# A change to a kernel

A Trainium2 kernel in Tile. Each change is traced through the code before it is run; then its result is given, and at the end why.

## The inputs

From the reference program:

~~~python
D_MODEL = 1024
BATCH = 1
SEQ = 2048
DEPTH = 1
CHUNK = 64
N_MIXERS = 4
EPS = 1e-6
GLA_HEADS = 4
GLA_DK = (D_MODEL // 2) // GLA_HEADS
GLA_DV = D_MODEL // GLA_HEADS
GLA_GATE_RANK = 16
GLA_TAU = 16.0
GLA_IN = 2 * GLA_HEADS * GLA_DK + 2 * GLA_HEADS * GLA_DV + GLA_GATE_RANK
POOL_WINDOWS = (2, 4, 8, 16)
POOL_GROUPS = len(POOL_WINDOWS)
POOL_GW = D_MODEL // POOL_GROUPS
SSD_DINNER = 2 * D_MODEL
SSD_HEADDIM = 64
SSD_HEADS = SSD_DINNER // SSD_HEADDIM
SSD_GROUPS = 4
SSD_HPG = SSD_HEADS // SSD_GROUPS
SSD_STATE = 128
SSD_CONV = 4
SSD_CONV_DIM = SSD_DINNER + 2 * SSD_GROUPS * SSD_STATE
SSD_IN = SSD_DINNER + SSD_CONV_DIM + SSD_HEADS
SB_HEADS = 16
SB_HEADDIM = D_MODEL // SB_HEADS
SB_QBLOCK = 128
FFN_DIM = 2816
FFN_CONV = 3
kernel_name = 'hybrid_chunk_causal_encoder'
~~~

The reference program's inputs, by name, type and shape:

~~~text
x: float32 [1, 2048, 1024]
mix_norm_w: float32 [1, 1024]
ffn_norm_w: float32 [1, 1024]
final_norm_w: float32 [1024]
gla_w_in: float32 [1, 1024, 3088]
gla_w_gate2: float32 [1, 16, 512]
gla_b_gate: float32 [1, 512]
gla_norm_w: float32 [1, 1024]
gla_w_out: float32 [1, 1024, 1024]
pool_w: float32 [0, 4, 256, 256]
pool_b: float32 [0, 4, 256]
pool_scale: float32 [0, 1024]
ssd_w_in: float32 [0, 1024, 5152]
ssd_conv_w: float32 [0, 4, 3072]
ssd_conv_b: float32 [0, 3072]
ssd_dt_bias: float32 [0, 32]
ssd_a_log: float32 [0, 32]
ssd_d: float32 [0, 32]
ssd_norm_w: float32 [0, 2048]
ssd_w_out: float32 [0, 2048, 1024]
sb_w_qkv: float32 [0, 1024, 3072]
sb_w_out: float32 [0, 1024, 1024]
ffn_w_up: float32 [1, 1024, 5632]
ffn_conv_w: float32 [1, 3, 5632]
ffn_conv_b: float32 [1, 5632]
ffn_w_down: float32 [1, 2816, 1024]
~~~

## The kernel

This version passes the check below. Lines that stand in the diff are not repeated here, as marked.

~~~python
# ... lines 1 to 3 stand in the diff
from concourse import mybir
from concourse.masks import make_identity
from concourse._compat import with_exitstack
F32 = mybir.dt.float32
F32R = mybir.dt.float32r
BF16 = mybir.dt.bfloat16
AF = mybir.ActivationFunctionType
ALU = mybir.AluOpType
P = 128
EPS = 1e-6
def f32(ap):
    return ap.bitcast(F32)
@with_exitstack
def hybrid_kernel(
    ctx: ExitStack,
    tc: tile.TileContext,
    x: bass.AP,
    mix_norm_w: bass.AP,
    ffn_norm_w: bass.AP,
    final_norm_w: bass.AP,
    w_in: bass.AP,
    w_gate2: bass.AP,
    b_gate: bass.AP,
    gla_norm_w: bass.AP,
    w_out: bass.AP,
    w_up: bass.AP,
    conv_w: bass.AP,
    conv_b: bass.AP,
    w_down: bass.AP,
    out: bass.AP,
):
    nc = tc.nc
    x = x[0]
    out = out[0]
    w_in, w_gate2, gla_norm_w, w_out = w_in[0], w_gate2[0], gla_norm_w[0], w_out[0]
    w_up, conv_w, conv_b, w_down = w_up[0], conv_w[0], conv_b[0], w_down[0]
    S, D = x.shape
    F = w_down.shape[0]
    H, DK, DV, RANK = 4, 128, 256, 16
    CH = 64
    T = 512
    NB = S // T
    NT = T // P
    KT = D // P
    NF = F // P
# ... lines 49 to 55 stand in the diff
    sp = ctx.enter_context(tc.tile_pool(name="sp", bufs=1))
    ps = ctx.enter_context(tc.tile_pool(name="ps", bufs=4, space=bass.MemoryType.PSUM))
    def mm_ps(name):
        return ps.tile([P, 512], F32, tag="mm", name=name, bufs=4)
    def aux_ps(name):
# ... lines 61 to 132 stand in the diff
            nc.vector.tensor_sub(lo, src, f32(hi))
# ... lines 134 to 158 stand in the diff
        nc.vector.tensor_scalar(var, ssq, 1.0 / n, EPS, op0=ALU.mult, op1=ALU.add)
        rstd = sp.tile([P, 1], F32, tag="rstd", name=f"rstd_{name}", bufs=4)
        nc.gpsimd.tensor_tensor(rstd, var, neghalf, op=ALU.pow)
        return rstd
    def norm_weight(w, name):
        nw = sp.tile([P, D], F32, tag="nw", name=f"nw_{name}", bufs=1)
        nc.sync.dma_start(nw, w.partition_broadcast(P))
        return nw
    def transpose_split(src, hi, lo, tt, name):
        for g in range(KT // 4):
            pt = aux_ps(f"pt_{name}_{g}")
            for j in range(4):
                kt = 4 * g + j
                nc.tensor.transpose(pt[:, j * P:(j + 1) * P], src[:, kt * P:(kt + 1) * P], ident)
# ... lines 173 to 377 stand in the diff
            t = sp.tile([P, 512], F32, tag="t2k", name=f"t_{n}", bufs=5)
            nc.scalar.activation(t, pu, AF.Identity, scale=cw[:, 2, c:c + 1], bias=cw[:, 3, c:c + 1])
            nc.gpsimd.tensor_copy(halo[:, c, :], u[:, T:T + 2])
            nc.vector.scalar_tensor_tensor(t, u[:, 0:T], cw[:, 0, c:c + 1], t, op0=ALU.mult, op1=ALU.add)
            nc.vector.scalar_tensor_tensor(t, u[:, 1:T + 1], cw[:, 1, c:c + 1], t, op0=ALU.mult, op1=ALU.add)
            if i == 0:
# ... lines 384 to 445 stand in the diff
    "ffn_w_up", "ffn_conv_w", "ffn_conv_b", "ffn_w_down",
]
_OUTS = [((1, 2048, 1024), "float32")]
def kernel(**inputs):
    import numpy as _np
    import concourse.bacc as _bacc
    import concourse.tile as _tile
    from concourse import mybir as _mybir
    from concourse.bass_utils import run_bass_kernel_spmd as _run
    nc = _bacc.Bacc("TRN2", target_bir_lowering=False, num_devices=1, dynamic_dma_scratch_size=1024)
    arrays, args = {}, []
    for name in _INS:
        a = _np.ascontiguousarray(inputs[name])
        arrays[f"in_{name}_dram"] = a
        args.append(nc.dram_tensor(f"in_{name}_dram", a.shape, _mybir.dt.from_np(a.dtype), kind="ExternalInput").ap())
    for i, (shape, dtype) in enumerate(_OUTS):
        dt = _mybir.dt.from_np(_np.dtype(dtype))
        args.append(nc.dram_tensor(f"out_{i}_dram", shape, dt, kind="ExternalOutput").ap())
    with _tile.TileContext(nc) as tc:
        hybrid_kernel(tc, *args)
    r = _run(nc, [arrays], core_ids=[0])
    got = tuple(r.results[0][f"out_{i}_dram"] for i in range(len(_OUTS)))
    return got[0]
~~~

## The check

Each version is built for the chip and then run in the instruction-level simulator with its race detector on. The run must end, and the outputs must be finite and agree with the reference within bounds. A version can fail by a data race, a semaphore race, a deadlock, NaN or inf, wrong values, a read of memory that it has not written, or a refusal by the build. The simulator fills memory that was never written with NaN and refuses most reads of bytes that still belong to an earlier tile. Tile gives a tile its slot at its first write; tiles of one tag take their slots in the order in which the code first writes them, while other ready work may be reordered; a deadlock over slots is found when the kernel is built.

## Change 1, to the kernel above

~~~diff
--- before.py
+++ after.py
@@ -1,3 +1,5 @@
+import heapq
+import itertools
 from contextlib import ExitStack
 import concourse.bass as bass
 import concourse.tile as tile
@@ -49,7 +51,15 @@
     NCH = T // CH
     QSCALE = float(DK) ** -0.5
     ITAU = 1.0 / 16.0
-    GRP = 4
+    GRP = 2
+    WB = 24
+    AB = 8
+    RB = 3
+    PACE = 1.8
+    WX = 1
+    DLY = 4.0
+    NLY = 5.5
+    TB1 = 8.0
     cst = ctx.enter_context(tc.tile_pool(name="cst", bufs=1))
     hp = ctx.enter_context(tc.tile_pool(name="hp", bufs=1))
     wp = ctx.enter_context(tc.tile_pool(name="wp", bufs=1))
@@ -61,72 +71,73 @@
         return ps.tile([P, 512], F32, tag="aux", name=name, bufs=4)
     ident = cst.tile([P, P], F32, name="ident")
     make_identity(nc, ident)
-    later_f = sp.tile([P, 512], F32, tag="t2k", name="later_f", bufs=5)
-    nc.gpsimd.memset(later_f[:, :P], 1.0)
-    nc.gpsimd.affine_select(
-        out=later_f[:, :P], in_=later_f[:, :P], compare_op=ALU.is_gt, fill=0.0,
-        base=0, pattern=[[-1, P]], channel_multiplier=1,
-    )
-    nc.gpsimd.memset(later_f[CH:P, 0:CH], 0.0)
-    later = cst.tile([P, P], F32R, name="later")
-    nc.vector.tensor_copy(later, later_f[:, :P])
-    IW = 2 * NCH - 2
-    ind_f = sp.tile([P, 512], F32, tag="t2k", name="ind_f", bufs=5)
-    nc.gpsimd.memset(ind_f[:, :IW], 0.0)
-    nc.gpsimd.memset(ind_f[0:CH, NCH - 2:NCH - 1], 1.0)
-    nc.gpsimd.memset(ind_f[CH:P, NCH - 1:NCH], 1.0)
-    inchunk = cst.tile([P, IW], F32R, name="inchunk")
-    nc.vector.tensor_copy(inchunk, ind_f[:, :IW])
     neghalf = cst.tile([P, 1], F32, name="neghalf")
     nc.gpsimd.memset(neghalf, -0.5)
-    w2raw = sp.tile([P, 512], F32, tag="t2k", name="w2raw", bufs=5)
-    for i in range(6):
-        nc.sync.dma_start(w2raw[i * RANK:(i + 1) * RANK, :], w_gate2)
-    for i in range(2):
-        nc.sync.dma_start(w2raw[96 + i:97 + i, :], b_gate)
-    w2s = cst.tile([P, 512], F32R, name="w2s")
-    nc.vector.tensor_copy(w2s[0:98, :], w2raw[0:98, :])
-    nc.vector.tensor_sub(w2s[64:96, :], w2raw[64:96, :], f32(w2s[64:96, :]))
-    nc.vector.tensor_sub(w2s[96:98, :], w2raw[96:98, :], f32(w2s[96:98, :]))
-    nc.vector.tensor_copy(w2s[96:97, :], w2raw[96:97, :])
-    GC = 2 * H * DK + 2 * H * DV
-    wgraw = cst.tile([P, KT, RANK], F32, name="wgraw")
-    nc.sync.dma_start(wgraw, w_in[:, GC:GC + RANK].rearrange("(kt p) c -> p kt c", p=P))
-    wghl = cst.tile([P, KT, 96], F32R, name="wghl")
-    wgh0 = cst.tile([P, KT, 96], F32R, name="wgh0")
-    nc.gpsimd.memset(f32(wgh0), 0.0)
-    for i in range(3):
-        nc.vector.tensor_copy(wghl[:, :, 32 * i:32 * i + 16], wgraw)
-        nc.vector.tensor_copy(wgh0[:, :, 32 * i:32 * i + 16], wgraw)
-        nc.vector.tensor_sub(
-            wghl[:, :, 32 * i + 16:32 * i + 32], wgraw, f32(wghl[:, :, 32 * i:32 * i + 16])
+    later = cst.tile([P, P], F32R, name="later")
+    IW = 2 * NCH - 2
+    inchunk = cst.tile([P, IW], F32R, name="inchunk")
+    def masks():
+        later_f = sp.tile([P, 512], F32, tag="t2k", name="later_f", bufs=5)
+        nc.gpsimd.memset(later_f[:, :P], 1.0)
+        nc.gpsimd.affine_select(
+            out=later_f[:, :P], in_=later_f[:, :P], compare_op=ALU.is_gt, fill=0.0,
+            base=0, pattern=[[-1, P]], channel_multiplier=1,
         )
+        nc.gpsimd.memset(later_f[CH:P, 0:CH], 0.0)
+        nc.vector.tensor_copy(later, later_f[:, :P])
+        ind_f = sp.tile([P, 512], F32, tag="t2k", name="ind_f", bufs=5)
+        nc.gpsimd.memset(ind_f[:, :IW], 0.0)
+        nc.gpsimd.memset(ind_f[0:CH, NCH - 2:NCH - 1], 1.0)
+        nc.gpsimd.memset(ind_f[CH:P, NCH - 1:NCH], 1.0)
+        nc.vector.tensor_copy(inchunk, ind_f[:, :IW])
     cw = cst.tile([P, 4, 2 * NF], F32, name="cw")
     nwT = cst.tile([P, KT], F32, name="nwT")
-    rows = sp.tile([P, 512], F32, tag="t2k", name="rows", bufs=5)
-    for k in range(3):
-        nc.sync.dma_start(rows[:2 * NF, k * P:(k + 1) * P], conv_w[k].rearrange("(f p) -> f p", p=P))
-    nc.sync.dma_start(rows[:2 * NF, 3 * P:4 * P], conv_b.rearrange("(f p) -> f p", p=P))
-    rows2 = sp.tile([P, 512], F32, tag="t2k", name="rows2", bufs=5)
-    nc.sync.dma_start(rows2[:KT, :P], gla_norm_w.rearrange("(f p) -> f p", p=P))
-    pt = aux_ps("pt_c")
-    for k in range(4):
-        nc.tensor.transpose(pt[:, k * 2 * NF:(k + 1) * 2 * NF], rows[:2 * NF, k * P:(k + 1) * P], ident[:2 * NF, :2 * NF])
-    nc.vector.tensor_copy(cw.rearrange("p a b -> p (a b)"), pt[:, :8 * NF])
-    pt = aux_ps("pt_n")
-    nc.tensor.transpose(pt[:, :KT], rows2[:KT, :P], ident[:KT, :KT])
-    nc.vector.tensor_copy(nwT, pt[:, :KT])
+    def vectors():
+        rows = sp.tile([P, 512], F32, tag="t2k", name="rows", bufs=5)
+        for k in range(3):
+            nc.sync.dma_start(rows[:2 * NF, k * P:(k + 1) * P], conv_w[k].rearrange("(f p) -> f p", p=P))
+        nc.sync.dma_start(rows[:2 * NF, 3 * P:4 * P], conv_b.rearrange("(f p) -> f p", p=P))
+        rows2 = sp.tile([P, 512], F32, tag="t2k", name="rows2", bufs=5)
+        nc.sync.dma_start(rows2[:KT, :P], gla_norm_w.rearrange("(f p) -> f p", p=P))
+        pt = aux_ps("pt_c")
+        for k in range(4):
+            nc.tensor.transpose(pt[:, k * 2 * NF:(k + 1) * 2 * NF], rows[:2 * NF, k * P:(k + 1) * P], ident[:2 * NF, :2 * NF])
+        nc.vector.tensor_copy(cw.rearrange("p a b -> p (a b)"), pt[:, :8 * NF])
+        pt = aux_ps("pt_n")
+        nc.tensor.transpose(pt[:, :KT], rows2[:KT, :P], ident[:KT, :KT])
+        nc.vector.tensor_copy(nwT, pt[:, :KT])
+    w2s = cst.tile([P, 512], F32R, name="w2s")
+    wghl = cst.tile([P, KT, 96], F32R, name="wghl")
+    def gate_weights():
+        w2raw = sp.tile([P, 512], F32, tag="t2k", name="w2raw", bufs=5)
+        for i in range(6):
+            nc.sync.dma_start(w2raw[i * RANK:(i + 1) * RANK, :], w_gate2)
+        for i in range(2):
+            nc.sync.dma_start(w2raw[96 + i:97 + i, :], b_gate)
+        nc.vector.tensor_copy(w2s[0:98, :], w2raw[0:98, :])
+        nc.vector.tensor_sub(w2s[64:96, :], w2raw[64:96, :], f32(w2s[64:96, :]))
+        nc.vector.tensor_sub(w2s[96:98, :], w2raw[96:98, :], f32(w2s[96:98, :]))
+        nc.vector.tensor_copy(w2s[96:97, :], w2raw[96:97, :])
+        GC = 2 * H * DK + 2 * H * DV
+        wgraw = cst.tile([P, KT, RANK], F32, name="wgraw")
+        nc.sync.dma_start(wgraw, w_in[:, GC:GC + RANK].rearrange("(kt p) c -> p kt c", p=P))
+        for i in range(3):
+            nc.vector.tensor_copy(wghl[:, :, 32 * i:32 * i + 16], wgraw)
+            nc.vector.tensor_sub(
+                wghl[:, :, 32 * i + 16:32 * i + 32], wgraw, f32(wghl[:, :, 32 * i:32 * i + 16])
+            )
     state = [cst.tile([P, DV], F32, name=f"state{h}") for h in range(H)]
-    for h in range(H):
-        nc.gpsimd.memset(state[h], 0.0)
     halo = cst.tile([P, 2 * NF, 2], F32, name="halo")
-    nc.gpsimd.memset(halo, 0.0)
     gstk = cst.tile([P, T], F32R, name="gstk")
-    nc.gpsimd.memset(f32(gstk[96:98, :]), 1.0)
     qhi = cst.tile([P, NT, 3 * CH], F32R, name="qhi")
     qlo = cst.tile([P, NT, 3 * CH], F32R, name="qlo")
-    nc.gpsimd.memset(f32(qhi[:, :, CH:2 * CH]), 0.0)
-    nc.gpsimd.memset(f32(qlo[:, :, CH:2 * CH]), 0.0)
+    def fills():
+        for h in range(H):
+            nc.gpsimd.memset(state[h], 0.0)
+        nc.gpsimd.memset(halo, 0.0)
+        nc.gpsimd.memset(f32(gstk[96:98, :]), 1.0)
+        nc.gpsimd.memset(f32(qhi[:, :, CH:2 * CH]), 0.0)
+        nc.gpsimd.memset(f32(qlo[:, :, CH:2 * CH]), 0.0)
     def split(hi, lo, src, scale=None):
         if scale is None:
             nc.scalar.copy(hi, src)
@@ -134,25 +145,58 @@
         else:
             nc.scalar.activation(hi, src, AF.Copy, scale=scale)
             nc.vector.scalar_tensor_tensor(lo, src, scale, f32(hi), op0=ALU.mult, op1=ALU.subtract)
-    def load_split(src, shape, name, scales=None):
-        raw = wp.tile([P, 1024], F32, tag="raw", name=f"raw_{name}", bufs=3)
-        n, m = shape
-        rv = raw[:, :n * m].rearrange("p (a b) -> p a b", b=m)
-        nc.sync.dma_start(rv, src)
-        step = max(1, 512 // m)
-        if n == 1:
-            step = 1
-        pieces = []
-        for i in range(0, n, step):
-            w = step * m
-            hi = wp.tile([P, 512], F32R, tag="w", name=f"wh_{name}_{i}", bufs=26)
-            lo = wp.tile([P, 512], F32R, tag="w", name=f"wl_{name}_{i}", bufs=26)
-            split(hi[:, :w], lo[:, :w], raw[:, i * m:i * m + w], None if scales is None else scales[i])
-            for j in range(step):
-                pieces.append((hi[:, j * m:(j + 1) * m], lo[:, j * m:(j + 1) * m]))
-        return pieces
-    def rstd_of(src, n, name):
-        junk = sp.tile([P, 1024], BF16, tag="junk", name=f"junk_{name}", bufs=1)
+    class Weights:
+        def __init__(self):
+            self.specs, self.raws, self.out = [], {}, {}
+            self.emitted, self.loaded, self.freed, self.credit = 0, 0, 0, 0.0
+            self.first, self.count = {}, {}
+        def add(self, key, loads):
+            self.first[key] = 2 * len(self.specs)
+            self.count[key] = 2 * len(loads)
+            for i, (ds, scales) in enumerate(loads):
+                self.specs.append((f"{key}_{i}", ds, scales))
+        def load(self):
+            if self.loaded < len(self.specs):
+                n, ds, _ = self.specs[self.loaded]
+                raw = wp.tile([P, 2, 512], F32, tag="raw", name=f"raw_{n}", bufs=RB)
+                for view, src in ds:
+                    nc.sync.dma_start(view(raw), src)
+                self.raws[self.loaded] = raw
+                self.loaded += 1
+        def emit(self):
+            i = self.emitted
+            n, _, scales = self.specs[i // 2]
+            while self.loaded <= i // 2:
+                self.load()
+            raw = self.raws[i // 2]
+            hi = wp.tile([P, 512], F32R, tag="w", name=f"wh_{n}_{i % 2}", bufs=WB)
+            lo = wp.tile([P, 512], F32R, tag="w", name=f"wl_{n}_{i % 2}", bufs=WB)
+            split(hi, lo, raw[:, i % 2, :], None if scales is None else scales[i % 2])
+            self.out[i] = (hi, lo)
+            self.emitted += 1
+            if i % 2 == 1:
+                del self.raws[i // 2]
+                while self.loaded < self.emitted // 2 + RB:
+                    if self.loaded >= len(self.specs):
+                        break
+                    self.load()
+        def get(self, key, j=None):
+            f, n = self.first[key], self.count[key]
+            j = n - 1 if j is None else j
+            while self.emitted <= f + j:
+                self.emit()
+            return self.out[f + j]
+        def free(self, n=1):
+            self.freed += n
+        def pace(self, us):
+            self.credit = min(self.credit + us / PACE, 1.5)
+            while self.credit >= 1 and self.emitted < 2 * len(self.specs) and 2 * (self.emitted - self.freed) + 2 + WX <= WB:
+                self.credit -= 1
+                self.emit()
+    W = Weights()
+    def rstd_of(src, n, name, junk=None):
+        if junk is None:
+            junk = sp.tile([P, 1024], BF16, tag="t2k", name=f"junk_{name}", bufs=5)
         ssq = sp.tile([P, 1], F32, tag="ssq", name=f"ssq_{name}", bufs=4)
         nc.scalar.activation(junk[:, :n], src, AF.Square, accum_out=ssq)
         var = sp.tile([P, 1], F32, tag="var", name=f"var_{name}", bufs=4)
@@ -173,205 +217,235 @@
             pv = pt.rearrange("p (a b) -> p a b", b=P)
             sl = (slice(None), slice(4 * g, 4 * g + 4), slice(tt * P, (tt + 1) * P))
             split(hi[sl], lo[sl], pv)
-    def mm3(ps_ap, pairs):
-        n = len(pairs)
+    seq = itertools.count()
+    clock = {"now": 0.0, "busy": False}
+    delayed = []
+    def later_do(us, fn):
+        heapq.heappush(delayed, (clock["now"] + us, next(seq), fn))
+        if us <= 0:
+            adv(0)
+    def adv(us):
+        clock["now"] += us
+        if clock["busy"]:
+            return
+        clock["busy"] = True
+        W.pace(us)
+        while delayed and delayed[0][0] <= clock["now"]:
+            heapq.heappop(delayed)[-1]()
+        clock["busy"] = False
+    def flush():
+        while delayed:
+            heapq.heappop(delayed)[-1]()
+    def mm3(ps_ap, n, pairs, used=None):
         for i, ((ah, al), (bh, bl)) in enumerate(pairs):
             nc.tensor.matmul(ps_ap, ah, bl, start=(i == 0), stop=False)
             nc.tensor.matmul(ps_ap, al, bh, start=False, stop=False)
             nc.tensor.matmul(ps_ap, ah, bh, start=False, stop=(i == n - 1))
-    delayed = []
-    def later_do(n, fn):
-        delayed.append([n, fn])
-    def tick():
-        for d in delayed:
-            d[0] -= 1
-        while delayed and delayed[0][0] <= 0:
-            delayed.pop(0)[1]()
-    def flush():
-        while delayed:
-            delayed.pop(0)[1]()
-    def phase_a(b):
-        hT = (
-            hp.tile([P, KT, T], F32R, tag="hTh", name=f"hTh_{b}"),
-            hp.tile([P, KT, T], F32R, tag="hTl", name=f"hTl_{b}"),
-        )
-        nw = norm_weight(mix_norm_w, f"mix{b}")
-        for tt in range(NT):
-            xt = sp.tile([P, D], F32, tag="x", name=f"x_{b}_{tt}", bufs=2)
-            nc.sync.dma_start(xt, x[b * T + tt * P:b * T + (tt + 1) * P, :])
-            rstd = rstd_of(xt, D, f"a{b}_{tt}")
-            nc.vector.scalar_tensor_tensor(xt, xt, rstd, nw, op0=ALU.mult, op1=ALU.mult)
-            transpose_split(xt, hT[0], hT[1], tt, f"a{b}_{tt}")
-        return hT
-    def phase_b(b, hT):
+            if used is not None:
+                used(i)
+            adv(3 * 0.216 * ps_ap.free_size() / 512)
+    def big(name):
+        return hp.tile([P, KT, T], F32R, tag="big", name=name, bufs=4)
+    def load_x(b, tt, tag="x"):
+        xt = sp.tile([P, D], F32, tag=tag, name=f"{tag}_{b}_{tt}", bufs=2 if tag == "x" else NT)
+        nc.sync.dma_start(xt, x[b * T + tt * P:b * T + (tt + 1) * P, :])
+        return xt
+    def phase_a(b, tt, hT, nw, xt, h, us):
+        rstd = rstd_of(xt, D, f"a{b}_{tt}", h if h is not xt else None)
+        nc.vector.scalar_tensor_tensor(h, xt, rstd, nw, op0=ALU.mult, op1=ALU.mult)
+        later_do(us, lambda: transpose_split(h, hT[0], hT[1], tt, f"a{b}_{tt}"))
+    gate = {}
+    def phase_b1(b, hT):
         pg = mm_ps(f"pg_{b}")
         for kt in range(KT):
             nc.tensor.matmul(pg[:96, :], wghl[:, kt, :], hT[0][:, kt, :], start=(kt == 0), stop=False)
-            nc.tensor.matmul(pg[:96, :], wgh0[:, kt, :], hT[1][:, kt, :], start=False, stop=(kt == KT - 1))
+            nc.tensor.matmul(pg[:96, :], wghl[:, kt, :], hT[1][:, kt, :], start=False, stop=(kt == KT - 1))
         nc.scalar.copy(gstk[0:96, :], pg[0:96, :])
         nc.vector.tensor_sub(gstk[32:64, :], pg[32:64, :], f32(gstk[32:64, :]))
-        pge = aux_ps(f"pge_{b}")
-        E = sp.tile([P, NT, H * DK], F32, tag="E", name=f"E_{b}")
+    def phase_b2(b, t0, t1, t2):
+        dec = sp.tile([P, H, NCH], F32, tag="dec", name=f"dec_{b}")
+        E2 = [sp.tile([P, 2, H * DK], F32, tag="x", name=f"E_{b}_{i}", bufs=2) for i in range(NT // 2)]
+        E = [E2[tt // 2][:, tt % 2, :] for tt in range(NT)]
+        es, pzs, L, pges = [], [], [], []
+        def softplus():
+            for tt in range(NT):
+                pz = aux_ps(f"pz_{b}_{tt}")
+                nc.tensor.matmul(pz, gstk[0:98, tt * P:(tt + 1) * P], w2s[0:98, :], start=True, stop=True)
+                e = sp.tile([P, 512], F32, tag="t2k", name=f"e_{b}_{tt}", bufs=5)
+                nc.scalar.activation(e, pz, AF.Abs)
+                nc.scalar.activation(e, e, AF.Exp, scale=-1.0)
+                es.append(e)
+                pzs.append(pz)
+            for tt in range(NT):
+                nc.scalar.activation(es[tt], es[tt], AF.Ln, bias=1.0)
+                nc.vector.scalar_tensor_tensor(es[tt], pzs[tt], 0.0, es[tt], op0=ALU.min, op1=ALU.subtract)
+            for tt in range(2):
+                halves(tt)
+        def halves(tt):
+            lh = hp.tile([P, T], F32R, tag="oa", name=f"lh_{b}_{tt}", bufs=AB)
+            ll = hp.tile([P, T], F32R, tag="oa", name=f"ll_{b}_{tt}", bufs=AB)
+            split(lh, ll, es[tt])
+            L.append((lh, ll))
+        def sums(tt):
+            if tt + 2 < NT:
+                halves(tt + 2)
+            pd = mm_ps(f"pd_{b}_{tt}")
+            for i in range(2):
+                nc.tensor.matmul(pd, later, L[tt][1 - i], start=(i == 0), stop=(i == 1))
+            if tt == 0:
+                pges.append(aux_ps(f"pge_{b}"))
+            ind = inchunk[:, NCH - 2 - 2 * tt:2 * NCH - 2 - 2 * tt]
+            for i in range(2):
+                nc.tensor.matmul(pges[0][:NCH, :], ind, L[tt][1 - i], start=(tt == 0 and i == 0), stop=(tt == NT - 1 and i == 1))
+            nc.scalar.activation(E[tt], pd, AF.Exp, scale=ITAU)
+        def ends():
+            dc = sp.tile([P, 512], F32, tag="t2k", name=f"dc_{b}", bufs=5)
+            nc.scalar.activation(dc[:NCH, :], pges[0][:NCH, :], AF.Exp, scale=ITAU)
+            later_do(1.5, lambda: decs(dc))
+        def decs(dc):
+            pt = aux_ps(f"pdec_{b}")
+            for h in range(H):
+                nc.tensor.transpose(pt[:, h * NCH:(h + 1) * NCH], dc[:NCH, h * DK:(h + 1) * DK], ident[:NCH, :NCH])
+            nc.vector.tensor_copy(dec.rearrange("p a b -> p (a b)"), pt[:, :H * NCH])
+            for r in gate["raw"]:
+                nc.scalar.activation(r, r, AF.Silu)
+            gate["open"] = True
+        later_do(t0, softplus)
         for tt in range(NT):
-            pz = mm_ps(f"pz_{b}_{tt}")
-            nc.tensor.matmul(pz, gstk[0:98, tt * P:(tt + 1) * P], w2s[0:98, :], start=True, stop=True)
-            e = sp.tile([P, 512], F32, tag="t2k", name=f"e_{b}_{tt}", bufs=5)
-            nc.scalar.activation(e, pz, AF.Abs)
-            nc.scalar.activation(e, e, AF.Exp, scale=-1.0)
-            nc.scalar.activation(e, e, AF.Ln, bias=1.0)
-            nc.vector.scalar_tensor_tensor(e, pz, 0.0, e, op0=ALU.min, op1=ALU.subtract)
-            lh = sp.tile([P, 512], F32R, tag="t2k", name=f"lh_{b}_{tt}", bufs=5)
-            ll = sp.tile([P, 512], F32R, tag="t2k", name=f"ll_{b}_{tt}", bufs=5)
-            split(lh, ll, e)
-            pd = mm_ps(f"pd_{b}_{tt}")
-            nc.tensor.matmul(pd, later, ll, start=True, stop=False)
-            nc.tensor.matmul(pd, later, lh, start=False, stop=True)
-            ind = inchunk[:, NCH - 2 - 2 * tt:2 * NCH - 2 - 2 * tt]
-            nc.tensor.matmul(pge[:NCH, :], ind, ll, start=(tt == 0), stop=False)
-            nc.tensor.matmul(pge[:NCH, :], ind, lh, start=False, stop=(tt == NT - 1))
-            nc.scalar.activation(E[:, tt, :], pd, AF.Exp, scale=ITAU)
-        dc = sp.tile([P, 512], F32, tag="t2k", name=f"dc_{b}", bufs=5)
-        nc.scalar.activation(dc[:NCH, :], pge[:NCH, :], AF.Exp, scale=ITAU)
-        pt = aux_ps(f"pdec_{b}")
-        for h in range(H):
-            nc.tensor.transpose(pt[:, h * NCH:(h + 1) * NCH], dc[:NCH, h * DK:(h + 1) * DK], ident[:NCH, :NCH])
-        dec = sp.tile([P, H, NCH], F32, tag="dec", name=f"dec_{b}")
-        nc.vector.tensor_copy(dec.rearrange("p a b -> p (a b)"), pt[:, :H * NCH])
+            later_do(t0 + t1 + t2 * tt, lambda tt=tt: sums(tt))
+        later_do(t0 + t1 + t2 * NT, ends)
         return E, dec
     wv = w_in.rearrange("(kt p) c -> p kt c", p=P)
     OQ, OK_, OV, OR = 0, H * DK, 2 * H * DK, 2 * H * DK + H * DV
-    def prep_r(b, h):
+    wov = w_out.rearrange("(vt p) c -> p vt c", p=P)
+    wuv = w_up.rearrange("(kt p) c -> p kt c", p=P)
+    def part(a, b, w):
+        return lambda raw: raw[:, :, a:b] if w is None else raw.rearrange("p a b -> p (a b)").rearrange("p (a b) -> p a b", b=w)[:, a:b, :]
+    def add_r(b, h):
         c = OR + h * DV
-        out_ = []
-        for g in range(2):
-            out_ += load_split(wv[:, 4 * g:4 * g + 4, c:c + DV], (4, DV), f"r{b}_{h}_{g}")
-        return out_
-    def prep_q(b, h):
-        c = OQ + h * DK
-        return load_split(wv[:, :, c:c + DK], (KT, DK), f"q{b}_{h}")
-    def prep_kv(b, h):
-        ck, cv = OK_ + h * DK, OV + h * DV
-        out_ = []
-        W = DK + DV
-        for g in range(KT // 2):
-            raw = wp.tile([P, 1024], F32, tag="raw", name=f"raw_kv{b}_{h}_{g}", bufs=3)
-            rv = raw[:, :2 * W].rearrange("p (a b) -> p a b", b=W)
-            nc.sync.dma_start(rv[:, :, 0:DK], wv[:, 2 * g:2 * g + 2, ck:ck + DK])
-            nc.sync.dma_start(rv[:, :, DK:W], wv[:, 2 * g:2 * g + 2, cv:cv + DV])
-            for j in range(2):
-                hi = wp.tile([P, 512], F32R, tag="w", name=f"wh_kv{b}_{h}_{g}_{j}", bufs=26)
-                lo = wp.tile([P, 512], F32R, tag="w", name=f"wl_kv{b}_{h}_{g}_{j}", bufs=26)
-                split(hi[:, :W], lo[:, :W], rv[:, j, :])
-                out_.append((hi[:, :W], lo[:, :W]))
-        return out_
-    def prep_wo(b, dh):
-        out_ = []
-        for g in range(KT // 2):
-            out_ += load_split(
-                w_out.rearrange("(vt p) c -> p vt c", p=P)[:, 2 * g:2 * g + 2, dh * 512:(dh + 1) * 512],
-                (2, 512), f"wo{b}_{dh}_{g}", scales=[nwT[:, 2 * g + j:2 * g + j + 1] for j in range(2)],
-            )
-        return out_
-    def comp_r(b, h, hT, w, rs):
-        for tt in range(NT):
-            pr = mm_ps(f"pr_{b}_{h}_{tt}")
-            mm3(pr[:, :DV], [((hT[0][:, kt, tt * P:(tt + 1) * P], hT[1][:, kt, tt * P:(tt + 1) * P]), w[kt]) for kt in range(KT)])
-            r = sp.tile([P, DV], F32, tag="rs", name=f"rs_{b}_{h}_{tt}", bufs=4)
+        W.add(f"r{b}_{h}", [([(part(0, 4, DV), wv[:, 4 * g:4 * g + 4, c:c + DV])], None) for g in range(KT // 4)])
+    def add_qkv(b, h):
+        cols = ((OQ + h * DK, 0, DK), (OK_ + h * DK, DK, 2 * DK), (OV + h * DV, 2 * DK, 2 * DK + DV))
+        W.add(f"q{b}_{h}", [
+            ([(part(o, e, None), wv[:, 2 * g:2 * g + 2, c:c + e - o]) for c, o, e in cols], None) for g in range(KT // 2)
+        ])
+    def add_o(b, dh):
+        W.add(f"o{b}_{dh}", [
+            (
+                [(part(0, 512, None), wov[:, 2 * g:2 * g + 2, dh * 512:(dh + 1) * 512])],
+                [nwT[:, 2 * g + j:2 * g + j + 1] for j in range(2)],
+            ) for g in range(KT // 2)
+        ])
+    def add_u(b, f):
+        W.add(f"u{b}_{f}", [([(part(0, KT, P), wuv[:, :, c * P:(c + 1) * P])], None) for c in (f, NF + f)])
+    def add_d(b, f):
+        W.add(f"d{b}_{f}", [([(part(0, 512, None), w_down[f * P:(f + 1) * P, :].rearrange("p (a c) -> p a c", a=2))], None)])
+    def w_r(b, h, kt):
+        hi, lo = W.get(f"r{b}_{h}", kt // 2)
+        o = (kt % 2) * DV
+        return hi[:, o:o + DV], lo[:, o:o + DV]
+    def w_q(b, h, kt, a, e):
+        hi, lo = W.get(f"q{b}_{h}", kt)
+        return hi[:, a:e], lo[:, a:e]
+    def w_u(b, f, i, kt):
+        hi, lo = W.get(f"u{b}_{f}", 2 * i + kt // 4)
+        o = (kt % 4) * P
+        return hi[:, o:o + P], lo[:, o:o + P]
+    def hs(hT, kt, sl):
+        return hT[0][:, kt, sl], hT[1][:, kt, sl]
+    def comp_r_tile(b, h, hT, tt, rs):
+        pr = mm_ps(f"pr_{b}_{h}_{tt}")
+        ts = slice(tt * P, (tt + 1) * P)
+        mm3(pr[:, :DV], KT, ((hs(hT, kt, ts), w_r(b, h, kt)) for kt in range(KT)), lambda i: W.free() if tt == NT - 1 and i % 2 == 1 else None)
+        r = sp.tile([P, DV], F32, tag="rs", name=f"rs_{b}_{h}_{tt}", bufs=4)
+        if not gate["open"]:
+            nc.scalar.copy(r, pr[:, :DV])
+            gate["raw"].append(r)
+        else:
             nc.scalar.activation(r, pr[:, :DV], AF.Silu)
-            rs.append(r)
-            tick()
-    def comp_q(b, h, hT, w):
+        rs.append(r)
+    def comp_q(b, h, hT):
         pq = mm_ps(f"pq_{b}_{h}")
-        mm3(pq, [(w[kt], (hT[0][:, kt, :], hT[1][:, kt, :])) for kt in range(KT)])
+        mm3(pq, KT, ((w_q(b, h, kt, 0, DK), hs(hT, kt, slice(0, T))) for kt in range(KT)))
         pv = pq.rearrange("p (a c s) -> p a c s", c=2, s=CH)
         for c in range(2):
             sl = (slice(None), slice(None), slice(2 * c * CH, (2 * c + 1) * CH))
             nc.scalar.activation(qhi[sl], pv[:, :, c, :], AF.Copy, scale=QSCALE)
             nc.vector.scalar_tensor_tensor(qlo[sl], pv[:, :, c, :], QSCALE, f32(qhi[sl]), op0=ALU.mult, op1=ALU.subtract)
-        tick()
-    def comp_kv(b, h, hT, w, E, dec, rs, oT):
+    def comp_kv(b, h, hT, E, dec, rs, oT):
         for tt in range(NT):
             n = f"{b}_{h}_{tt}"
             pp = mm_ps(f"pkv_{n}")
-            W = DK + DV
-            mm3(pp[:, :W], [((hT[0][:, kt, tt * P:(tt + 1) * P], hT[1][:, kt, tt * P:(tt + 1) * P]), w[kt]) for kt in range(KT)])
+            ts = slice(tt * P, (tt + 1) * P)
+            N = DK + DV
+            mm3(pp[:, :N], KT, ((hs(hT, kt, ts), w_q(b, h, kt, DK, 512)) for kt in range(KT)), lambda i, tt=tt: W.free() if tt == NT - 1 else None)
             kd = sp.tile([P, DK], F32, tag="kd", name=f"kd_{n}", bufs=2)
-            nc.vector.tensor_mul(kd, pp[:, :DK], E[:, tt, h * DK:(h + 1) * DK])
+            nc.vector.tensor_mul(kd, pp[:, :DK], E[tt][:, h * DK:(h + 1) * DK])
             kh = sp.tile([P, DK], F32R, tag="kh", name=f"kh_{n}", bufs=2)
             kl = sp.tile([P, DK], F32R, tag="kl", name=f"kl_{n}", bufs=2)
             split(kh, kl, kd)
             vh = sp.tile([P, DV], F32R, tag="vh", name=f"vh_{n}", bufs=2)
             vl = sp.tile([P, DV], F32R, tag="vl", name=f"vl_{n}", bufs=2)
-            split(vh, vl, pp[:, DK:W])
-            later_do(1, lambda tt=tt, n=n, kh=kh, kl=kl, vh=vh, vl=vl: scan_k(b, h, tt, n, kh, kl, vh, vl, dec, rs, oT))
-            tick()
+            split(vh, vl, pp[:, DK:N])
+            later_do(DLY, lambda tt=tt, n=n, kh=kh, kl=kl, vh=vh, vl=vl: scan_k(b, h, tt, n, kh, kl, vh, vl, dec, rs, oT))
     def scan_k(b, h, tt, n, kh, kl, vh, vl, dec, rs, oT):
         S_ = []
         for c in range(2):
             pk = aux_ps(f"pk_{n}_{c}")
             r = slice(c * CH, (c + 1) * CH)
-            mm3(pk[:, :DV], [((kh[r, :], kl[r, :]), (vh[r, :], vl[r, :]))])
+            mm3(pk[:, :DV], 1, [((kh[r, :], kl[r, :]), (vh[r, :], vl[r, :]))])
             ci = 2 * tt + c
             nc.vector.scalar_tensor_tensor(state[h], state[h], dec[:, h, ci:ci + 1], pk[:, :DV], op0=ALU.mult, op1=ALU.add)
             sh = sp.tile([P, DV], F32R, tag="sh", name=f"sh_{n}_{c}", bufs=3)
             sl = sp.tile([P, DV], F32R, tag="sl", name=f"sl_{n}_{c}", bufs=3)
             split(sh, sl, state[h])
             S_.append((sh, sl))
-        later_do(1, lambda: scan_o(b, h, tt, n, S_, rs, oT))
+        later_do(DLY, lambda: scan_o(b, h, tt, n, S_, rs, oT))
     def scan_o(b, h, tt, n, S_, rs, oT):
         po = aux_ps(f"po_{n}")
         pairs = [((qhi[:, tt, c * CH:c * CH + P], qlo[:, tt, c * CH:c * CH + P]), S_[c]) for c in range(2)]
-        mm3(po[:, :DV], pairs)
-        rstd = rstd_of(po[:, :DV], DV, f"o{n}")
+        mm3(po[:, :DV], 2, pairs)
         og = sp.tile([P, DV], F32, tag="og", name=f"og_{n}", bufs=2)
+        rstd = rstd_of(po[:, :DV], DV, f"o{n}", og)
         nc.vector.scalar_tensor_tensor(og, po[:, :DV], rstd, rs[tt], op0=ALU.mult, op1=ALU.mult)
-        later_do(1, lambda: scan_x(b, h, tt, n, og, oT))
+        later_do(DLY, lambda: scan_x(b, h, tt, n, og, oT))
     def scan_x(b, h, tt, n, og, oT):
         pt = aux_ps(f"px_{n}")
         for j in range(2):
             nc.tensor.transpose(pt[:, j * P:(j + 1) * P], og[:, j * P:(j + 1) * P], ident)
-        for j in range(2):
-            sl = (slice(None), slice(tt * P, (tt + 1) * P))
-            hi, lo = oT[2 * h + j]
-            split(hi[sl], lo[sl], pt[:, j * P:(j + 1) * P])
-    def phase_d(b, oT, wo):
-        h2T = (
-            hp.tile([P, KT, T], F32R, tag="hTh", name=f"h2Th_{b}"),
-            hp.tile([P, KT, T], F32R, tag="hTl", name=f"h2Tl_{b}"),
-        )
+        sl = (slice(None), slice(2 * h, 2 * h + 2), slice(tt * P, (tt + 1) * P))
+        split(oT[0][sl], oT[1][sl], pt[:, :DV].rearrange("p (a b) -> p a b", b=P))
+    def phase_d(b, oT):
+        h2T = (big(f"h2Th_{b}"), big(f"h2Tl_{b}"))
         nw = norm_weight(ffn_norm_w, f"ffn{b}")
         x1 = []
         for dh in range(2):
-            w = wo(dh)
             for tt in range(NT):
                 n = f"{b}_{dh}_{tt}"
                 if dh == 0:
-                    xt = sp.tile([P, D], F32, tag="x1", name=f"x1_{b}_{tt}", bufs=NT)
-                    nc.sync.dma_start(xt, x[b * T + tt * P:b * T + (tt + 1) * P, :])
-                    x1.append(xt)
+                    x1.append(load_x(b, tt, "x1") if b > 0 else x0[tt])
                 py = mm_ps(f"py_{n}")
-                mm3(py, [((oT[vt][0][:, tt * P:(tt + 1) * P], oT[vt][1][:, tt * P:(tt + 1) * P]), w[vt]) for vt in range(KT)])
+                ts = slice(tt * P, (tt + 1) * P)
+                mm3(py, KT, (((oT[0][:, vt, ts], oT[1][:, vt, ts]), W.get(f"o{b}_{dh}", vt)) for vt in range(KT)), lambda i, tt=tt: W.free() if tt == NT - 1 else None)
                 sl = slice(dh * 512, (dh + 1) * 512)
                 nc.vector.tensor_add(x1[tt][:, sl], x1[tt][:, sl], py)
                 if dh == 1:
-                    rstd = rstd_of(x1[tt], D, f"d{b}_{tt}")
                     h2 = sp.tile([P, D], F32, tag="x", name=f"h2_{b}_{tt}", bufs=2)
+                    rstd = rstd_of(x1[tt], D, f"d{b}_{tt}", h2)
                     nc.vector.scalar_tensor_tensor(h2, x1[tt], rstd, nw, op0=ALU.mult, op1=ALU.mult)
-                    later_do(1, lambda tt=tt, h2=h2: transpose_split(h2, h2T[0], h2T[1], tt, f"d{b}_{tt}"))
-                tick()
-        flush()
+                    later_do(NLY, lambda tt=tt, h2=h2: transpose_split(h2, h2T[0], h2T[1], tt, f"d{b}_{tt}"))
         return x1, h2T
-    wuv = w_up.rearrange("(kt p) c -> p kt c", p=P)
-    def prep_u(b, f):
-        return [load_split(wuv[:, :, c * P:(c + 1) * P], (KT, P), f"u{b}_{c}") for c in (f, NF + f)]
-    def prep_d(b, f):
-        return load_split(w_down[f * P:(f + 1) * P, :].rearrange("p (a c) -> p a c", a=2), (2, 512), f"d{b}_{f}")
-    def comp_u(b, f, h2T, w):
+    def comp_u(b, f, h2T, parts=1):
         cv = []
+        pus = [mm_ps(f"pu_{b}_{c}") for c in (f, NF + f)]
+        n = T // parts
+        for p in range(parts):
+            for i in range(2):
+                ts = slice(p * n, (p + 1) * n)
+                mm3(pus[i][:, ts], KT, ((w_u(b, f, i, kt), hs(h2T, kt, ts)) for kt in range(KT)), lambda j, p=p: W.free() if p == parts - 1 and j % 4 == 3 else None)
         for i, c in enumerate((f, NF + f)):
             n = f"{b}_{c}"
-            pu = mm_ps(f"pu_{n}")
-            mm3(pu, [(w[i][kt], (h2T[0][:, kt, :], h2T[1][:, kt, :])) for kt in range(KT)])
+            pu = pus[i]
             u = sp.tile([P, T + 2], F32, tag="u", name=f"u_{n}", bufs=2)
             nc.gpsimd.tensor_copy(u[:, 0:2], halo[:, c, :])
             nc.scalar.copy(u[:, 2:T + 2], pu)
@@ -384,62 +458,96 @@
                 nc.scalar.activation(t, t, AF.Silu)
             cv.append(t)
         nc.vector.tensor_mul(cv[0], cv[0], cv[1])
-        ah = hp.tile([P, T], F32R, tag="oa", name=f"ah_{b}_{f}", bufs=16)
-        al = hp.tile([P, T], F32R, tag="oa", name=f"al_{b}_{f}", bufs=16)
+        ah = hp.tile([P, T], F32R, tag="oa", name=f"ah_{b}_{f}", bufs=AB)
+        al = hp.tile([P, T], F32R, tag="oa", name=f"al_{b}_{f}", bufs=AB)
         split(ah, al, cv[0])
-        tick()
         return ah, al
-    def comp_d(b, fs, aT, w, x1):
-        for dh in range(2):
-            for tt in range(NT):
-                py = aux_ps(f"pd_{b}_{fs[0]}_{dh}_{tt}")
-                mm3(py, [((aT[f][0][:, tt * P:(tt + 1) * P], aT[f][1][:, tt * P:(tt + 1) * P]), w[f][dh]) for f in fs])
+    def comp_d(b, fs, aT, x1, bank=aux_ps):
+        for tt in range(NT):
+            for dh in range(2):
+                py = bank(f"pd_{b}_{fs[0]}_{dh}_{tt}")
+                ts = slice(tt * P, (tt + 1) * P)
+                mm3(py, len(fs), (((aT[f][0][:, ts], aT[f][1][:, ts]), W.get(f"d{b}_{f}", dh)) for f in fs), lambda i, tt=tt: W.free() if tt == NT - 1 else None)
                 sl = slice(dh * 512, (dh + 1) * 512)
                 nc.vector.tensor_add(x1[tt][:, sl], x1[tt][:, sl], py)
-                tick()
-    def final(b, x1):
+    def final_tile(b, tt, x1, nw):
+        rstd = rstd_of(x1[tt], D, f"f{b}_{tt}")
+        nc.vector.scalar_tensor_tensor(x1[tt], x1[tt], rstd, nw, op0=ALU.mult, op1=ALU.mult)
+        nc.scalar.dma_start(out[b * T + tt * P:b * T + (tt + 1) * P, :], x1[tt])
+    groups = [list(range(i, min(i + GRP, NF))) for i in range(0, NF, GRP)]
+    for b in range(NB):
+        for h in range(H):
+            add_r(b, h)
+            add_qkv(b, h)
+        for dh in range(2):
+            add_o(b, dh)
+        add_u(b, 0)
+        for g, fs in enumerate(groups):
+            for f in fs:
+                if f + 1 < NF:
+                    add_u(b, f + 1)
+                if f == fs[0] and g > 0:
+                    for d in groups[g - 1]:
+                        add_d(b, d)
+        for d in groups[-1]:
+            add_d(b, d)
+    x0 = [load_x(0, 0, "x1")]
+    nw = norm_weight(mix_norm_w, "mix0")
+    for tt in range(1, NT):
+        x0.append(load_x(0, tt, "x1"))
+        W.load()
+    gate.update(open=False, raw=[])
+    hT = (big("hTh_0"), big("hTl_0"))
+    rs = []
+    for tt in range(NT):
+        if tt == 1:
+            gate_weights()
+            masks()
+            fills()
+        h = sp.tile([P, D], F32, tag="x", name=f"h_0_{tt}", bufs=2)
+        phase_a(0, tt, hT, nw, x0[tt], h, 0)
+        if tt > 0:
+            comp_r_tile(0, 0, hT, tt - 1, rs)
+    vectors()
+    phase_b1(0, hT)
+    E, dec = phase_b2(0, 2.0, TB1, 2.5)
+    for b in range(NB):
+        oT = (big(f"oTh_{b}"), big(f"oTl_{b}"))
+        for h in range(H):
+            if h > 0:
+                rs = []
+            for tt in range(len(rs), NT):
+                comp_r_tile(b, h, hT, tt, rs)
+            comp_q(b, h, hT)
+            while not gate["open"]:
+                heapq.heappop(delayed)[-1]()
+            comp_kv(b, h, hT, E, dec, rs, oT)
+        x1, h2T = phase_d(b, oT)
+        pend = None
+        for g, fs in enumerate(groups):
+            aT = {}
+            for f in fs:
+                aT[f] = comp_u(b, f, h2T, 2 if f == 0 else 1)
+                if b + 1 < NB and NF - 6 <= f < NF - 2:
+                    tt = f - (NF - 6)
+                    if tt == 0:
+                        hT = (big(f"hTh_{b + 1}"), big(f"hTl_{b + 1}"))
+                        nw = norm_weight(mix_norm_w, f"mix{b + 1}")
+                    xt = load_x(b + 1, tt)
+                    phase_a(b + 1, tt, hT, nw, xt, xt, 4.0)
+                if f == fs[0] and pend is not None:
+                    comp_d(b, *pend, x1)
+            pend = (fs, aT)
+        if b + 1 < NB:
+            gate.update(open=False, raw=[])
+            phase_b1(b + 1, hT)
+            rs = []
+            comp_r_tile(b + 1, 0, hT, 0, rs)
+            E, dec = phase_b2(b + 1, 0, TB1, 2.5)
+        comp_d(b, *pend, x1, mm_ps)
         nw = norm_weight(final_norm_w, f"fin{b}")
         for tt in range(NT):
-            rstd = rstd_of(x1[tt], D, f"f{b}_{tt}")
-            nc.vector.scalar_tensor_tensor(x1[tt], x1[tt], rstd, nw, op0=ALU.mult, op1=ALU.mult)
-            nc.scalar.dma_start(out[b * T + tt * P:b * T + (tt + 1) * P, :], x1[tt])
-    groups = [list(range(i, min(i + GRP, NF))) for i in range(0, NF, GRP)]
-    hT = phase_a(0)
-    for b in range(NB):
-        E, dec = phase_b(b, hT)
-        oT = [
-            (
-                hp.tile([P, T], F32R, tag="oa", name=f"oTh_{b}_{v}", bufs=16),
-                hp.tile([P, T], F32R, tag="oa", name=f"oTl_{b}_{v}", bufs=16),
-            )
-            for v in range(KT)
-        ]
-        for h in range(H):
-            rs = []
-            wr = prep_r(b, h)
-            wq = prep_q(b, h)
-            comp_r(b, h, hT, wr, rs)
-            wk = prep_kv(b, h)
-            comp_q(b, h, hT, wq)
-            comp_kv(b, h, hT, wk, E, dec, rs, oT)
-        flush()
-        x1, h2T = phase_d(b, oT, lambda dh: prep_wo(b, dh))
-        pend = None
-        wus = {0: prep_u(b, 0)}
-        for g, fs in enumerate(groups):
-            aT, wd = {}, {}
-            for f in fs:
-                if f + 1 < NF:
-                    wus[f + 1] = prep_u(b, f + 1)
-                aT[f] = comp_u(b, f, h2T, wus.pop(f))
-                if f == fs[0] and pend is not None:
-                    comp_d(b, *pend, x1)
-                wd[f] = prep_d(b, f)
-            pend = (fs, aT, wd)
-        if b + 1 < NB:
-            hT = phase_a(b + 1)
-        comp_d(b, *pend, x1)
-        final(b, x1)
+            later_do((20.0 + 4.0 * tt) if b + 1 < NB else 0, lambda b=b, tt=tt, x1=x1, nw=nw: final_tile(b, tt, x1, nw))
 _INS = [
     "x", "mix_norm_w", "ffn_norm_w", "final_norm_w",
     "gla_w_in", "gla_w_gate2", "gla_b_gate", "gla_norm_w", "gla_w_out",
~~~

### Trace

1. The diff in order.
- Imports `heapq`, `itertools`; constants change (`GRP = 2`, `WB = 24`, `AB = 8`, `NLY = 5.5`, `TB1 = 8.0`).
- Setup is put into `masks`, `vectors`, `gate_weights`, `fills`; `wgh0` goes.
- `load_split` becomes class `Weights` (tags `raw`, `w`).
- `junk` moves to `t2k` or to a caller's tile.
- `tick`/`flush` by count becomes a clock in microseconds, driven by `adv` in `mm3`.
- `hTh`/`hTl` become tag `big`, 4 slots, which now also holds `oT`; `oa` drops to 8.
- `phase_b` is split, with raw `rs` held until `gate["open"]`.
- `phase_d` loses its closing `flush()`; `comp_u` gains `parts`.
- The main loop is rewritten; `final_tile` is delayed.

2. SBUF space, per partition, from printed shapes. Pool tags: big 65536, w 49152, raw 12288, oa 16384, x 8192, x1 16384, nw 4096, t2k 10240, rs 4096, kd 1024, kh/kl 2048, vh/vl 4096, sh/sl 6144, og 2048, u about 4160, small ones about 512: 206400 bytes. Constants: 512+32+512+64+2048+512+3072+704+32+4096+352+2048+6144 = 20128. The total is 226528 of 229376 bytes, and the scratch is set by `dynamic_dma_scratch_size=1024`, leaving about 1700. Against the old version: 32K `hT`, 32K `oa`, 52K `w`, 8K `E`, 2K `junk`, 3K `wgh0` = 129K, now 64K+16K+48K = 128K. Growth is negative, so space closes. PSUM stays at 4 + 4 banks.

3. Weight slots. `WB = 24` is 12 hi/lo pairs. For a head, `r` takes 4 pairs and `qkv` 8, so 12 are live at most before `comp_r_tile` frees at `tt == NT - 1`. `pace` emits only while `2 * (emitted - freed) + 3 <= 24`. In the FFN, `comp_d` of group 0 forces u3 (4 pairs) and d0, d1 (4 pairs): 8 live. No slot wait closes on itself.

4. Gate. `wghl` serves both hi and lo of `hT` in `phase_b1`; it adds one more small product and reads written columns, since the three trips fill 0:96. `gate_weights()` is called at tt == 1, before `phase_b1`. `fills` writes the ones in `gstk[96:98]` before `softplus`. The loop `while not gate["open"]` pops the heap until `decs` has run, so `dec` and `E` are written before `comp_kv`.

5. `oa` with 8 slots: could `halves(2)` wedge? At the end of a block `pend` holds 4 tiles and `halves(0..1)` takes 4. `sums(0)` is due 8.0 later, within the 10.37 of `comp_d`, and `halves(2)` then wants a slot, for instance that of `ah_{b}_20`. Its last readers in `comp_d` do not need `halves(2)`: they need weights already split and `mm` banks, whose evacuations are ready work that may be ordered ahead. No cycle is visible.

6. Is `qhi` overwritten before `scan_o` reads it? After the last `comp_kv` tile, `scan_o` comes about 8 later. The next head runs `comp_r_tile` four times, 4 × 8 × 0.324 = 10.4, and then `comp_q`'s 5.2 before its writes. The read is emitted first.

7. Is `oT` whole before `phase_d` reads it? For head 3, tile 0, `scan_x` is due about 12 after its `kv` tile. Three further `kv` tiles take 3 × 3.888 = 11.66, and vt = 6 is read another 3.9 later, at 15.5 or more. Tile 3 is due about 12 into `phase_d` and read at 15.55 + 3.9. This closes, with time spent inside the scans only moving `now` forward.

8. Is `h2T` whole before `comp_u` reads it? The old `flush()` after `phase_d` guaranteed that; it has been removed and only the clock remains. Let t3 be `now` after the `py` matmuls of dh = 1, tt = 3. One `py` costs 8 × 3 × 0.216 = 5.184.
- tt = 2 was queued at t3 − 5.184, so it is due at t3 + 0.316.
- tt = 3 is queued by `later_do(NLY, ...)` at t3, so it is due at t3 + 5.5.

9. `comp_u(b, f, h2T, 2 if f == 0 else 1)`: parts = 2, n = 256. Part 0 reads columns 0:256, for i = 0 and i = 1: 16 pairs at 3 × 0.216 × 256 / 512 = 0.324, making 5.184. The first `adv` brings `now` to t3 + 0.324 and runs the tt = 2 transposes. After the sixteenth, `now` = t3 + 5.184, below t3 + 5.5, so tt = 3 is still on the heap.

10. Part 1 begins: i = 0, kt = 0, `ts` = 256:512. In `mm3` the three matmuls come before `adv(...)`. They read `h2T[0][:, 0, 256:512]` and `h2T[1][:, 0, 256:512]`, columns 384:512 included. Only afterwards does `adv(0.324)` reach t3 + 5.508 and pop `transpose_split(..., 3, ...)`, whose `split(hi[sl], lo[sl], pv)` writes 384:512.

11. Can anything else move the clock in that window? Only `mm3` and `later_do(us <= 0)` call `adv`; the former adds time when a delayed scan runs. The scans of head 3 ended in the dh = 0 pass (20.7 long), `final_tile` and `transpose_split` call no `mm3`, and for b = 0 no `final_tile` exists yet. Float rounding is far below the 0.316 gap. `free_size()` is not printed; 0.216 per 512 columns agrees with the Trainium skill's warm N=512 matmul gap of about 216 ns, so it counts elements.

12. What is in those bytes? For `big`, first writes go `hTh_0`, `hTl_0`, `oTh_0`, `oTl_0`, then `h2Th_0`, `h2Tl_0`, which reuse the two `hT` slots. With kt = 0, columns 384:512 of `h2Th_0` have had no write under that name and still hold `hTh_0`. Tile orders conflicting accesses by the order traced; a write traced after the read becomes a later overwrite, so no wait mends it. All four blocks repeat it.

13. Remaining places. `final_tile` in the last block uses delay 0 and is run at once by `adv(0)`; the missing call of `flush` loses nothing there. `hT` of block b+1 is written by delays of 4.0 with two more `comp_u` after f = 19, at 10.4 each, so it is complete before `phase_b1`. `nw` has one slot, and `final_tile` ends by 32 into a block, long before the next `norm_weight`.

14. Weighing: space, slots, gates and the other delays close. Step 10 is certain in trace order on every schedule: in block 0 the first pair of part 1 reads 128 columns of `h2T` that still belong to `hT`. The forecast is that the simulator refuses that read.

Verdict before the run: it reads memory that it has not written, or goes out of bounds (chance of passing: 8 in 100).

### Result

The version read memory that it had not written, or went out of bounds.

~~~text
RuntimeError: Attempt to read data for sbuf tensor h2Tl_0_2313 (id: 420) accessed memory that's potentially conflicting with
  - hTh_0_109 (line 248, id: 30)
~~~

## Trying a fix

Steps 8 to 10 found this: `h2Tl_0_2313` is the lo half that part 1's first matmul reads, and `hTh_0_109` the slot's earlier owner. `NLY = 5.5` outlasts part 0's 5.184. The repair must make the last transposes fall due within part 0.

~~~diff
--- before.py
+++ after.py
@@ -59,5 +59,5 @@
     WX = 1
     DLY = 4.0
-    NLY = 5.5
+    NLY = 5.0
     TB1 = 8.0
     cst = ctx.enter_context(tc.tile_pool(name="cst", bufs=1))
~~~

With 5.0 the tt = 3 transposes fall due at t3 + 5.0, and the sixteenth `adv` of part 0 reaches t3 + 5.184 and traces them before part 1 reads columns 384:512. The 0.184 margin dwarfs rounding; tt = 2 is traced at t3. No tile or byte is added. The remaining risk is a hidden fault in later blocks; the `oT`, `qhi` and gate delays recount as safe. Chance of passing: 86 in 100.

The patched version passed the check.

The run confirms that tracing the last transposes earlier cures the fault, with outputs within bounds; it was not run on a chip. `NLY = 5.0` gives up 0.5 of delay on every `phase_d` transpose. The order still rests on the clock, 0.184 inside part 0, with nothing that enforces it. A drain of the `d{b}_{tt}` transposes before the part of `comp_u` that reads them would state it whatever their due times, so the repair need not make them fall due within part 0.

## Why change 1 failed

The deciding rule, that most reads of bytes that still belong to an earlier tile are refused, a matmul operand's as here included, comes from the stated check and the message. Before the change, the `tick()` that followed each `later_do(1, ...)` in `phase_d` traced every transpose ahead of `comp_u`, and the `flush()` that closed `phase_d` guaranteed it. A chip would be harmed: by the code, the write is traced after its reader, so stale `hT` values would enter the product (not run).

The trace in hindsight. Steps 8 to 10 decided it and hold: the sums recount. Step 12 is false in one pairing, "columns 384:512 of `h2Th_0` ... still hold `hTh_0`": the message puts the lo half there, and the first matmul of `mm3` takes that half as `bl`. The failing run got past the build, which closes the doubts of steps 2, 3 and 5 as far as building goes. Step 12's claim for all four blocks was not shown, since the failing run stopped in block 0. The patched version passed, so no second fault showed. The order of `oT` before `phase_d` and of `qhi` before `comp_q` still rests on modelled delays.

To carry over. Where a change replaces a drain of deferred work by modelled delays, add up the modelled time from queueing to the first reader, and check whether the reader is emitted before the clock advances.
